# A change to a kernel

A Trainium2 kernel in Tile. Each change is traced through the code before it is run; then its result is given, and at the end why.

## The inputs

From the reference program:

~~~python
D_MODEL = 1024
BATCH = 1
SEQ = 256
DEPTH = 2
MLSTM_INNER = 2 * D_MODEL
MLSTM_HEADS = 4
MLSTM_HEAD_DIM = MLSTM_INNER // MLSTM_HEADS
MLSTM_CONV = 4
QKV_BLOCK = 4
MLSTM_CHUNK = 128
S5_GROUP = 16
S5_GROUPS = D_MODEL // S5_GROUP
S5_STATE = 64
S5_CHUNK = 128
DT_MIN = 0.001
DT_MAX = 0.1
D_FF = 2816
N_EXPERTS = 8
TOP_K = 2
N_EVEN = (DEPTH + 1) // 2
N_ODD = DEPTH // 2
DEEPNORM_ALPHA = (2 * DEPTH) ** 0.25
DEEPNORM_BETA = (8 * DEPTH) ** -0.25
LN_EPS = 1e-5
GRID_W = 64
CTX_LEN = 256
N_MIXERS = 3
EPS = 1e-6
ROPE_BASE = 10000.0
Q_BLOCK = 128
N_MOD = 6
MLA_HEADS = 8
MLA_NOPE = 128
MLA_ROPE = 64
MLA_V = 128
MLA_Q_RANK = 384
MLA_KV_RANK = 256
HG_HEADS = 8
HG_DK = D_MODEL // HG_HEADS
HG_DV = D_MODEL // HG_HEADS
HG_CHUNK = 64
DF_HEADS = 8
DF_DQK = D_MODEL // (2 * DF_HEADS)
DF_DV = 2 * DF_DQK
D_FF_2 = -(-(8 * D_MODEL) // (3 * 256)) * 256
N_MLA = (DEPTH + N_MIXERS - 1) // N_MIXERS
N_HG = (DEPTH + N_MIXERS - 2) // N_MIXERS
N_DF = DEPTH // N_MIXERS
def setup_inputs(seed=0):
    out = dict(first_inputs(seed))
    for name, value in second_inputs(seed + 1).items():
        if name != "x":
            out[name + "_2"] = value
    return out
def setup_inputs(seed=0):
    import zlib
    import numpy as np
    out = dict(_drawn_inputs(seed))
    spreads = {}
    factors = {'ada_b': 3.279,
     'ln_mix_g': 2.729,
     'ln_mix_b': 2.83,
     'ln_ffn_g': 2.924,
     'ln_ffn_b': 2.824,
     'mlstm_conv_b': 6.962,
     'mlstm_norm_w': 8.0,
     'mlstm_skip': 8.0,
     's5_lambda_re': 64.0,
     's5_lambda_im': 40.512,
     's5_b_re': 64.0,
     's5_b_im': 64.0,
     's5_c_re': 46.016,
     's5_c_im': 64.0,
     's5_log_dt': 55.424,
     's5_b_glu': 6.132,
     'norm1_w_2': 7.053,
     'norm2_w_2': 6.452,
     'mla_q_norm_w_2': 8.0,
     'mla_kv_norm_w_2': 8.0,
     'mla_qn_w_2': 8.0,
     'mla_qr_w_2': 8.0,
     'mla_kn_w_2': 8.0,
     'mla_kr_w_2': 8.0,
     'hg_o_norm_w_2': 27.082}
    for name, (base, spread) in spreads.items():
        noise = np.random.default_rng([zlib.crc32(name.encode()), seed]).standard_normal(out[name].shape)
        drawn = base * np.exp(spread * noise) if base else spread * noise
        out[name] = jnp.asarray(drawn.astype(out[name].dtype))
    for name, factor in factors.items():
        out[name] = (out[name] * factor).astype(out[name].dtype)
    return out
~~~

## The kernel

This version passes the check below. Parts that the changes do not touch are left out, as marked.

~~~python
import math
from contextlib import ExitStack
import numpy as np
import concourse.bass as bass
import concourse.tile as tile
from concourse import mybir
F32 = mybir.dt.float32
FR = mybir.dt.float32r
I32 = mybir.dt.int32
U32 = mybir.dt.uint32
AF = mybir.ActivationFunctionType
OP = mybir.AluOpType
AX = mybir.AxisListType
PSUM = bass.MemoryType.PSUM
P = 128
D = 1024
T = 256
NT = 2
KD = 8
FF = 2816
KF = 22
NE = 8
# ... lines 23 to 47 left out
        self.parts, self.at, self.n = [], {}, 0
# ... lines 49 to 53 left out
        self.at[name] = (self.n, f.shape[1], a.shape[0], a.shape[1:])
# ... lines 55 to 65 left out
def _c_mlstm(g):
# ... lines 67 to 82 left out
    oh = np.zeros((4, 4, P), f)
    for h in range(4):
        oh[h, h] = 1.0
# ... lines 86 to 209 left out
class Ring:
    def __init__(self, K, pre, raw, half, dma):
        self.K, self.pre, self.raw, self.half, self.dma = K, pre, raw, half, dma
        self.more, self.n = None, 0
    def load(self, src, shape):
        K = self.K
# ... lines 216 to 225 left out
    def split(self, src, shape):
        K = self.K
        h = K.wp.tile([P] + list(shape), FR, name=self.pre + "wh", tag=self.pre + "wh", bufs=self.half)
        l = K.wp.tile([P] + list(shape), FR, name=self.pre + "wl", tag=self.pre + "wl", bufs=self.half)
        K.split(h, l, src)
        return h, l
class Kern:
    def __init__(self, tc, A, cats, ctx):
# ... lines 234 to 237 left out
        self.xp = ctx.enter_context(tc.tile_pool(name="xp", bufs=1))
        self.rp = ctx.enter_context(tc.tile_pool(name="rp", bufs=1))
        self.dp = ctx.enter_context(tc.tile_pool(name="dp", bufs=1, space=bass.MemoryType.DRAM))
        self.ps = ctx.enter_context(tc.tile_pool(name="ps", bufs=1, space=PSUM))
        self.ring = Ring(self, "", 3, 3, self.nc.sync)
# ... lines 243 to 247 left out
        self.C = self.load_cat("cst", self.cp, self.nc.sync)
# ... lines 249 to 259 left out
    def psum(self, name="mm", bufs=None):
        return self.ps.tile([P, 512], F32, name=name, tag="mm", bufs=self.n_ps)
    def split(self, h, l, src):
        self.nc.scalar.copy(h, src)
        self.nc.vector.tensor_sub(l, src, h.bitcast(F32))
# ... lines 265 to 270 left out
        V = self.nc.vector
        t = pool.tile([P, n], I32, name="rq_t", tag="rq_t", bufs=2)
        V.tensor_scalar(t, v.bitcast(I32), 1, None, op0=OP.logical_shift_right)
# ... lines 274 to 303 left out
    def flush(self):
        while self.later:
            self.tick()
# ... lines 307 to 319 left out
    def lin_xs(self, units, Xh, Xl, kt, nt, evac, n=512):
        ps = [self.psum() for _ in range(nt)]
        k = 0
        for src, per in units:
            raw = self.ring.load(src, [per, n])
            step = max(1, 1024 // n)
            for a in range(0, per, step):
                b = min(per, a + step)
                h, l = self.ring.split(raw[:, a:b], [b - a, n])
                for kk in range(b - a):
                    for t in range(nt):
                        ts = slice(t * P, (t + 1) * P)
# ... lines 332 to 337 left out
    def acc_xs(self, src, Xh, Xl, ps, first, last, per=4):
        raw = self.ring.load(src, [per, 512])
        for a in range(0, per, 2):
            h, l = self.ring.split(raw[:, a:a + 2], [2, 512])
            for kk in range(2):
                k = a + kk
                for t, p in enumerate(ps):
                    ts = slice(t * P, (t + 1) * P)
                    self.mm3(p, Xh[:, k, ts], Xl[:, k, ts], h[:, kk], l[:, kk], first and k == 0, last and k == per - 1)
        self.tick()
    def affine_T(self, srcs, G, B, dh, dl=None):
        nc = self.nc
        for kk in range(0, KD, 2):
            p = self.psum("tp")
            for j in range(2):
                for t in range(NT):
                    nc.tensor.transpose(p[:, j * T + t * P:j * T + (t + 1) * P],
                                        srcs[t][:, (kk + j) * P:(kk + j + 1) * P], self.C["ident"])
            self.affine_split(p, kk, G, B, dh, dl)
    def affine_split(self, p, kk, G, B, dh, dl=None, w=T):
# ... lines 358 to 386 left out
        self.mods, self.gates, self.ada_fin, self.ada_store = {}, {}, [], []
        self.ada_todo = [(l, ch, hf) for l in range(4) for ch in range(6) for hf in range(2)]
    def ada_pump(self, n):
        nc = self.nc
        for _ in range(min(n, len(self.ada_todo))):
# ... lines 392 to 401 left out
            acc = self.xp.tile([P, 512], F32, name="ada_acc", tag="ada_acc", bufs=2)
# ... lines 403 to 407 left out
    def ada_finish(self):
# ... lines 409 to 412 left out
        l, ch, hf, c0, w, acc = self.ada_fin.pop(0)
# ... lines 414 to 424 left out
        if hf == 0:
            self.gates[l, ch] = self.dp.tile([w, D], F32, name=f"gate{l}{ch}")
# ... lines 427 to 429 left out
        bt = self.xp.tile([2, 512], F32, name="ada_bt", tag="ada_bt", bufs=1)
# ... lines 431 to 449 left out
        V = self.nc.vector
# ... lines 451 to 462 left out
    def stats(self, n=2):
        return self.xp.tile([P, NT, n, 6], F32, name="st", tag="st", bufs=2)
# ... lines 465 to 471 left out
        V = nc.vector
# ... lines 473 to 480 left out
    def ln_affine(self, x, st, g, b):
        V, S, Po = self.nc.vector, self.nc.scalar, self.nc.gpsimd
# ... lines 483 to 489 left out
        own = [(0, halves[0]), (0, halves[1]), (1, halves[0])]
# ... lines 491 to 505 left out
    def xtile(self, name):
        return self.xp.tile([P, NT, D], F32, name=name, tag="x", bufs=2)
    def uT(self):
        h = self.xp.tile([P, KD, T], FR, name="uTh", tag="uTh", bufs=1)
        l = self.xp.tile([P, KD, T], FR, name="uTl", tag="uTl", bufs=1)
        return h, l
# ... lines 512 to 518 left out
    def mlstm(self, start, evac_out, before_out):
        nc, tc, A, C = self.nc, self.tc, self.A, self.C
        V, S, Te = nc.vector, nc.scalar, nc.tensor
        with ExitStack() as st:
            mp = st.enter_context(tc.tile_pool(name="ml", bufs=1))
# ... lines 524 to 531 left out
            def gate_maps():
                G = mp.tile([P, 32, 32], F32, name="G")
                V.memset(G, 0.0)
                for i, n in enumerate("qkv"):
                    wg = mp.tile([P, 16, 4, 8], F32, name="wg", tag="hn", bufs=2)
# ... lines 537 to 546 left out
            uh, ul = start()
            xm = mp.tile([P, 16, T], F32, name="xm")
            xc = mp.tile([P, 16, T], F32, name="xc")
            for u in range(8):
# ... lines 551 to 564 left out
                if u == 2:
                    G = gate_maps()
# ... lines 567 to 579 left out
            a, mx, on = ip, fp, e
# ... lines 581 to 595 left out
            for t in range(NT):
                ts = slice(t * P, (t + 1) * P)
# ... lines 598 to 601 left out
            acc = [[self.psum("acc") for _ in range(NT)] for _ in range(2)]
# ... lines 603 to 684 left out
            def turned(h):
# ... lines 686 to 688 left out
                for t in range(NT):
                    ts = slice(t * P, (t + 1) * P)
# ... lines 691 to 723 left out
    def swiglu(self, uh, ul, w13, w2, w2t, evac_out):
        nc, tc = self.nc, self.tc
        with ExitStack() as st:
            fp = st.enter_context(tc.tile_pool(name="ff", bufs=1))
            acc = [[self.psum("acc") for _ in range(NT)] for _ in range(2)]
# ... lines 729 to 756 left out
        V, S = nc.vector, nc.scalar
        k = cos
        V.tensor_scalar(k, ph, 1.0 / (2 * math.pi), 12582912.0, op0=OP.mult, op1=OP.add)
        V.tensor_scalar(k, k, 12582912.0, None, op0=OP.subtract)
# ... lines 761 to 764 left out
        S.activation(cos, cos, AF.Sin, bias=self.halfpi, scale=-1.0)
        S.activation(sin, ph, AF.Sin)
    def s5_prep(self, sp, tp):
        V, S = self.nc.vector, self.nc.scalar
        self.K5 = self.load_cat("cs5c", sp)
        K = self.load_cat("cs5", tp)
# ... lines 771 to 774 left out
        def t32(name):
            return tp.tile([P, 32], F32, name=name)
# ... lines 777 to 794 left out
        kk = tp.tile([P, 6, 32], F32, name="kk")
# ... lines 796 to 799 left out
        V.tensor_tensor(den, den, t0, op=OP.add)
# ... lines 801 to 803 left out
        V.tensor_tensor(t0, t0, t1, op=OP.add)
        V.tensor_tensor(kr, t0, den, op=OP.mult)
        V.tensor_tensor(t0, pi[:, 1], K["lr"], op=OP.mult)
        V.tensor_tensor(t1, am, K["li"], op=OP.mult)
        V.tensor_tensor(t0, t0, t1, op=OP.subtract)
        V.tensor_tensor(ki, t0, den, op=OP.mult)
# ... lines 810 to 819 left out
        V.tensor_scalar(th4, th, 4.0, None, op0=OP.mult)
# ... lines 821 to 825 left out
        tiles = {}
# ... lines 827 to 840 left out
    def s5_weights(self, i):
        nc, C, K, sp = self.nc, self.C, self.K5, self.sp
        V, S, Te = nc.vector, nc.scalar, nc.tensor
# ... lines 844 to 856 left out
        for g in range(2):
            q = slice(64 * g, 64 * g + 64)
            V.tensor_tensor(e["Cr"][q, :, :, g], m[0][q], m[1][q], op=OP.subtract)
            V.scalar_tensor_tensor(e["Ci"][q, :, :, g], m[2][q], -1.0, m[3][q], op0=OP.mult, op1=OP.subtract)
        Win = sp.tile([P, 2, 4, P], F32, name="Win", bufs=2)
        for c, nm in ((0, "Er"), (1, "Ei")):
            p = self.psum("Win")
            for j in range(4):
                Te.transpose(p[:, j * P:(j + 1) * P], e[nm][:, j].rearrange("p s g h -> p (s g h)"), C["ident"])
            nc.any.tensor_copy(Win[:, c], p.rearrange("p (j s) -> p j s", j=4))
        p = self.psum("L")
        for c, (el, er) in enumerate((("Er", "Cr"), ("Ei", "Ci"))):
            for j in range(4):
                for s in range(4):
                    w = P - 32 * s
                    Te.matmul(p[32 * s:32 * s + 32, j * P + 32 * s:(j + 1) * P],
# ... lines 873 to 875 left out
                              skip_group_check=True)
        pv = p.rearrange("p (j s) -> p j s", j=4)
        for s in range(4):
            q = slice(32 * s, 32 * s + 32)
            nc.any.tensor_copy(e["L"][q, :, 32 * s:], pv[q, :, 32 * s:])
        for j in range(4):
            V.scalar_tensor_tensor(e["L"][:, j], C["ident"], K["d4"][:, 4 * i + j:4 * i + j + 1], e["L"][:, j],
                                   op0=OP.mult, op1=OP.add)
        return e, Win
    def s5(self, n, G, B, after_u):
        nc, tc = self.nc, self.tc
        V, S, Te, Po = nc.vector, nc.scalar, nc.tensor, nc.gpsimd
        mg, pr, pi, qr, qi, bb, cs, sn = self.p5
        with ExitStack() as st:
            sp = self.s5c = st.enter_context(tc.tile_pool(name="s5", bufs=1))
            w5 = self.w5
            uT = self.xp.tile([P, KD, T], F32, name="u5T", tag="uTh", bufs=1)
            self.affine_T([n[:, t] for t in range(NT)], G, B, uT)
            U4 = sp.tile([P, 32, 64], F32, name="U4")
            uv = uT.rearrange("p i (c s) -> p i s c", s=4)
# ... lines 896 to 900 left out
            Y = uT.rearrange("p i (r c) -> p (i r) c", r=4)
            Zs, Xs = {}, {}
            def inputs(i):
                Win = w5[i][1]
                js = slice(4 * i, 4 * i + 4)
# ... lines 906 to 911 left out
                cb_ = cs[:, None, js].to_broadcast([P, 2, 4, 64])
                sb_ = sn[:, None, js].to_broadcast([P, 2, 4, 64])
# ... lines 914 to 918 left out
                Po.tensor_tensor(ta[:, 1], ta[:, 1], tb[:, 0], op=OP.subtract)
                Zs[i] = ta, cb_, sb_
            def states(i):
# ... lines 922 to 924 left out
                for c in range(2):
                    for j in range(4):
                        V.tensor_tensor_scan(z[:, c, j], mg[:, 4, 4 * i + j:4 * i + j + 1].to_broadcast([P, 64]), ta[:, c, j],
                                             0.0, op0=OP.mult, op1=OP.add)
                X = ta
                V.tensor_tensor(tb, z, sb_, op=OP.mult)
                V.tensor_tensor(z, z, cb_, op=OP.mult)
                Po.tensor_tensor(X[:, 0], z[:, 0], tb[:, 1], op=OP.subtract)
                Po.tensor_tensor(X[:, 1], z[:, 1], tb[:, 0], op=OP.add)
                Xs[i] = X
            inputs(0)
            for i in range(8):
                e = w5[i][0]
                js = slice(4 * i, 4 * i + 4)
# ... lines 939 to 943 left out
                for j in range(4):
                    Te.matmul(pY[:, j * 64:(j + 1) * 64], lhsT=e["L"][:, j], rhs=U4[:, 4 * i + j],
                              start=(j == 0), stop=False, skip_group_check=True)
                for c, er in enumerate(("Cr", "Ci")):
                    for j in range(4):
                        Te.matmul(pY[:, j * 64 + 1:(j + 1) * 64], lhsT=e[er][:, j, 1:5].rearrange("p m g h -> p (m g h)"),
                                  rhs=Xs[i][:, c, j, 0:63], start=False, stop=(c == 1), skip_group_check=True)
# ... lines 951 to 960 left out
            gh, gl = self.uT()
            for i in range(0, 8, 4):
                self.split(gh[:, i:i + 4], gl[:, i:i + 4], gT[:, i:i + 4])
        return gh, gl
    def glu(self, gh, gl, evac_out):
        nc, A = self.nc, self.A
        V, S = nc.vector, nc.scalar
# ... lines 968 to 972 left out
        for c in range(4):
            def ev(t, p, c=c):
                f = slice(256 * c, 256 * c + 256)
                sg = gp.tile([P, 256], F32, name="glu_g")
                V.tensor_tensor(sg, p[:, 256:], bg[:, f], op=OP.add)
                S.activation(sg, sg, AF.Sigmoid)
                vl = gp.tile([P, 256], F32, name="glu_v")
                V.tensor_tensor(vl, p[:, :256], bv[:, f], op=OP.add)
                V.tensor_tensor(vl, vl, sg, op=OP.mult)
                evac_out(t, f, vl)
            self.lin_xs([(A["glu"][c, kh], 4) for kh in range(2)], gh, gl, KD, NT, ev)
            self.ada_pump(1)
            if c < 2:
                self.side()
        st.close()
    def moe(self, n, G, B, after_u, acc, meanwhile, gate, st):
        nc, tc, A, C = self.nc, self.tc, self.A, self.C
        V, S, Te, Po = nc.vector, nc.scalar, nc.tensor, nc.gpsimd
# ... lines 991 to 1021 stand in the diff
            c1 = mp.tile(sq, F32, name="c1")
            c2 = mp.tile(sq, F32, name="c2")
            V.tensor_tensor(c2, a, b, op=OP.is_equal)
            V.tensor_tensor(c1, a, b, op=OP.is_gt)
            V.tensor_tensor(c2, c2, K["lower"][:, None].to_broadcast(sq), op=OP.mult)
            V.tensor_tensor(c1, c1, c2, op=OP.add)
            rk = mp.tile([P, NT, NE], F32, name="rk")
            V.reduce_sum(rk, c1, axis=AX.X)
            sel = mp.tile([P, NT, NE], F32, name="sel")
            V.tensor_scalar(sel, rk, 2.0, None, op0=OP.is_lt)
            self.side()
            p = self.psum("pos")
            Te.matmul(p[:, 0:8], lhsT=K["before"], rhs=sel[:, 0], start=True, stop=True)
            Te.matmul(p[:, 8:16], lhsT=C["ones"], rhs=sel[:, 0], start=True, stop=False)
            Te.matmul(p[:, 8:16], lhsT=K["before"], rhs=sel[:, 1], start=False, stop=True)
            Te.matmul(p[:, 16:24], lhsT=C["ones"], rhs=sel[:, 0], start=True, stop=False)
# ... lines 1038 to 1064 stand in the diff
                for t in range(NT):
                    for j in range(n):
                        e = e0 + j
                        V.tensor_scalar(oh[:, t, j], K["slot"], ps[:, t, e:e + 1], sel[:, t, e:e + 1],
                                        op0=OP.is_equal, op1=OP.mult)
                return oh
            def gather(oh, n, own):
                w = n * P
                xh, xl = own_x() if own else self.uT()
                for kk in range(0, KD, 2):
                    p = self.psum("gx")
                    for j in range(2):
                        k = kk + j
                        for t in range(NT):
                            for c, src in enumerate((th_, tl_)):
                                Te.matmul(p[:, j * T:j * T + w], lhsT=src[:, t, k * P:(k + 1) * P],
                                          rhs=oh[:, t, :n].rearrange("p a b -> p (a b)"),
                                          start=(t == 0 and c == 0), stop=(t == 1 and c == 1))
                    self.affine_split(p, kk, G, B, xh, xl, w)
                return xh, xl
            def routes(e, oh, j):
                o32 = oh[:, :, j].bitcast(F32)
                p = self.psum("ge")
                for t in range(NT):
                    Te.matmul(p[:, 0:NE], lhsT=o32[:, t], rhs=gt[:, t], start=(t == 0), stop=(t == 1))
                for t in range(NT):
                    Te.transpose(p[:, (1 + t) * P:(2 + t) * P], o32[:, t], C["ident"])
                ge = mp.tile([P, NE], F32, name="ge", tag="ge", bufs=4)
                V.tensor_copy(ge, p[:, :NE])
                ot = mp.tile([P, NT, P], FR, name="ot", tag="ot", bufs=4)
                nc.any.tensor_copy(ot, p[:, P:3 * P])
                return ge[:, e:e + 1], ot
            def output(ys, ge, ot, g=None):
# ... lines 1098 to 1104 stand in the diff
                    S.activation(yh[:, hf], ys[hf], AF.Copy, scale=ge)
                    V.scalar_tensor_tensor(yl[:, hf], ys[hf], ge, yh[:, hf].bitcast(F32), op0=OP.mult, op1=OP.subtract)
                def back():
                    for hf in range(2):
                        f = slice(512 * hf, 512 * hf + 512)
                        for t in range(NT):
                            q = self.psum("sc")
                            Te.matmul(q, lhsT=ot[:, t], rhs=yh[:, hf], start=True, stop=False)
                            Te.matmul(q, lhsT=ot[:, t], rhs=yl[:, hf], start=False, stop=True)
                            V.tensor_tensor(acc[:, t, f], acc[:, t, f], q, op=OP.add)
                            if g is not None:
                                V.bn_stats(st[:, t, hf], acc[:, t, f])
                self.defer(back)
            def expert(e, xh, xl, route, ahead, gf=None):
                ge, ot = route
                ys = []
                def down(g, hh, hl, per):
                    if g == 0:
                        ys.extend(self.psum("ys") for _ in range(2))
                    for hf in range(2):
                        src = A["m2"][e, hf, g] if per == 4 else A["m2t"][e, hf, 0]
                        self.acc_xs(src, hh, hl, ys[hf:hf + 1], g == 0, per < 4, per)
                    if per < 4:
                        output(ys, ge, ot, gf)
                for c in range(11):
                    g, i = c // 2, c % 2
                    if i == 0:
                        hh = mp.tile([P, 4, P], FR, name="mhh", tag="mhh", bufs=3)
                        hl = mp.tile([P, 4, P], FR, name="mhl", tag="mhl", bufs=3)
                    def ev(t, p, i=i, hh=hh, hl=hl):
                        sg = mp.tile([P, 256], F32, name="msg", tag="msg", bufs=2)
                        S.activation(sg, p[:, :256], AF.Silu)
                        V.tensor_tensor(sg, sg, p[:, 256:], op=OP.mult)
                        def turn():
                            q = self.psum("mT")
                            for a in range(2):
                                Te.transpose(q[:, a * P:(a + 1) * P], sg[:, a * P:(a + 1) * P], C["ident"])
                            self.split(hh[:, 2 * i:2 * i + 2], hl[:, 2 * i:2 * i + 2],
                                       q[:, :T].rearrange("p (a b) -> p a b", a=2))
                        self.defer(turn)
                    self.lin_xs([(A["m13"][e, c, kh], 4) for kh in range(2)], xh, xl, KD, 1, ev)
                    if i == 1 or c == 10:
# ... lines 1147 to 1175 stand in the diff
                gf = gate()
                def rest():
                    for t in range(NT):
                        S.mul(n[:, t], n[:, t], ALPHA)
                        for f in (slice(0, 512), slice(512, D)):
                            Po.tensor_tensor(acc[:, t, f], acc[:, t, f], gf[:, f], op=OP.mult)
                            Po.tensor_tensor(acc[:, t, f], acc[:, t, f], n[:, t, f], op=OP.add)
                expert(e, xh, xl, route[e], {4: rest}, gf)
            self.flush()
            self.ring.more = None
    def rms(self, ss, w, n, pool):
        v = pool.tile([P, w], F32, name="rm_v", tag="rm_v", bufs=2)
        self.nc.vector.tensor_scalar(v, ss, 1.0 / n, RMS_EPS, op0=OP.mult, op1=OP.add)
        return self.rsqrt(v, w, pool)
    def squares(self):
        return self.xp.tile([P, NT, 2], F32, name="sq2", tag="sq2", bufs=4)
    def square(self, ms, x, t, hf):
        s = slice(hf * 512, (hf + 1) * 512)
        self.nc.scalar.activation(self.junk(), x[:, t, s], AF.Square, scale=D ** -0.5, accum_out=ms[:, t, hf:hf + 1])
    def junk(self):
        return self.xp.tile([P, 512], F32, name="junk", tag="aft", bufs=2)
    def rms_rows(self, ys):
        nc = self.nc
        V, S = nc.vector, nc.scalar
        n = NT * len(ys)
        ms = self.xp.tile([P, 4], F32, name="ms", tag="ms", bufs=2)[:, :n]
# ... lines 1202 to 1208 left out
        z = self.rms(ms, n, 1.0, self.xp)
# ... lines 1210 to 1212 left out
    def rms_mod_T(self, *ys):
# ... lines 1214 to 1216 left out
        for (_, G, sh, uh, ul, _), u in zip(ys, us):
            self.affine_T(u, G, sh, uh, ul)
    def add_gated(self, x, gate, sq=None):
        nc = self.nc
        def ev(t, hf, p):
            s = slice(hf * 512, (hf + 1) * 512)
            tmp = self.xp.tile([P, 512], F32, name="gtd", tag="ada_acc", bufs=2)
# ... lines 1224 to 1229 left out
    def mla_tiles(self, pool, s):
        d = {n: pool.tile([P, k, T], FR, name=n + s) for n, k in (("qh", 3), ("ql", 3), ("kh", 2), ("kl", 2))}
# ... lines 1232 to 1235 left out
    def mla_in(self, xh, xl, d, rope):
        nc, A, C = self.nc, self.A, self.C
        V, S, Te = nc.vector, nc.scalar, nc.tensor
        pa = [self.psum("pa") for _ in range(NT)]
        pb = [self.psum("pb") for _ in range(NT)]
        for g in range(4):
            raw = self.ring.load(A["a_in"][g], [2, 704])
            for kk in range(2):
                h, l = self.ring.split(raw[:, kk], [704])
                kx = 2 * g + kk
                for t in range(NT):
                    ts = slice(t * P, (t + 1) * P)
                    self.mm3(pa[t][:, :384], xh[:, kx, ts], xl[:, kx, ts], h[:, :384], l[:, :384], kx == 0, kx == 7)
                    self.mm3(pb[t][:, :320], xh[:, kx, ts], xl[:, kx, ts], h[:, 384:], l[:, 384:], kx == 0, kx == 7)
# ... lines 1250 to 1253 left out
        wr = self.row("wr")[:, :768]
        nc.gpsimd.dma_start(wr, A["a_norm"])
        ss = self.xp.tile([P, NT, 3], F32, name="ss3", tag="ss3", bufs=2)
# ... lines 1257 to 1261 left out
        z = self.rms(ss.rearrange("p t i -> p (t i)"), 6, 1.0, self.xp)
        for t, cn in enumerate(cns):
            for i, (src, n, off) in enumerate(parts[t]):
                ro = 704 if i == 2 else off
                V.scalar_tensor_tensor(cn[:, off:off + n], src, z[:, 3 * t + i:3 * t + i + 1], wr[:, ro:ro + n],
                                       op0=OP.mult, op1=OP.mult)
        yield
        for t, cn in enumerate(cns):
            ts = slice(t * P, (t + 1) * P)
            p = self.psum("cT")
            for i in range(3):
                Te.transpose(p[:, i * P:(i + 1) * P], cn[:, i * P:(i + 1) * P], C["ident"])
            self.split(d["qh"][:, :, ts], d["ql"][:, :, ts], p[:, :384].rearrange("p (k t) -> p k t", k=3))
            p = self.psum("cT")
            for i in range(2):
                Te.transpose(p[:, i * P:(i + 1) * P], cn[:, 384 + i * P:384 + (i + 1) * P], C["ident"])
            self.split(d["kh"][:, :, ts], d["kl"][:, :, ts], p[:, :256].rearrange("p (k t) -> p k t", k=2))
            kr = cn[:, 640:704]
            kd = self.xp.tile([P, 2, 64], F32, name="kd", tag="kd", bufs=2)
            if rope:
                K = self.KA
# ... lines 1283 to 1289 left out
            Te.transpose(p[:, 384:512], kd.rearrange("p a b -> p (a b)"), C["ident"])
            nc.any.tensor_copy(d["krE"][0:64, ts], p[0:64, 384:512])
            nc.any.tensor_copy(d["krO"][64:128, ts], p[64:128, 384:512])
    def mla_stream(self, d, keys, pool, o, rope, proj):
        nc, A, C, K = self.nc, self.A, self.C, self.KA
        V, S, Te, Po = nc.vector, nc.scalar, nc.tensor, nc.gpsimd
        G = {}
        def product(slab, kt, w, sh, sl):
            raw = self.ring.load(slab, [kt, w])
            ps = [self.psum("u") for _ in range(NT)]
            for a in range(0, kt, 2):
                b = min(kt, a + 2)
                h, l = self.ring.split(raw[:, a:b], [b - a, w])
                for k in range(a, b):
                    for t in range(NT):
                        ts = slice(t * P, (t + 1) * P)
                        self.mm3(ps[t][:, :w], sh[:, k, ts], sl[:, k, ts], h[:, k - a], l[:, k - a], k == 0, k == kt - 1)
# ... lines 1307 to 1371 left out
        def scores(p, j):
# ... lines 1373 to 1380 left out
            for t in range(NT):
                ts = slice(t * P, (t + 1) * P)
# ... lines 1383 to 1395 left out
            def turn():
                pt = pool.tile([P, 4, T], F32, name="pt", tag="pt", bufs=2)
                for t in range(NT):
                    ts = slice(t * P, (t + 1) * P)
# ... lines 1400 to 1403 left out
                def out():
# ... lines 1405 to 1408 left out
                    oh, ol = o(h)
# ... lines 1410 to 1441 left out
    def mla_begin(self, ap):
# ... lines 1443 to 1455 left out
        own = lambda p: (knc[:, 2 * p:2 * p + 2], vc[:, :, T * p:T * p + T])
# ... lines 1457 to 1474 left out
    def mla_layer(self, x, ap):
        G, sh = self.gain(0, 0, 0)
        uh, ul = self.uT()
# ... lines 1478 to 1483 left out
        oh, ol = self.uT()
        kv = {}
        def own(p):
# ... lines 1487 to 1489 left out
        add = []
# ... lines 1491 to 1505 left out
    def ffn_both(self, ll, lc):
        nc, A = self.nc, self.A
        V, S = nc.vector, nc.scalar
        w13, w2, w2t = A["g130"], A["g20"], A["g2t0"]
        x, xc = ll[0], lc[0]
        with ExitStack() as st:
            fp = st.enter_context(self.tc.tile_pool(name="fb", bufs=1))
            xh = fp.tile([P, KD, 2 * T], FR, name="xbh")
            xl = fp.tile([P, KD, 2 * T], FR, name="xbl")
# ... lines 1515 to 1522 left out
            acc = fp.tile([P, 4, D], F32, name="acc")
            def down(g, hh, hl, per):
                for hf in range(2):
# ... lines 1526 to 1528 left out
                    for a in range(0, per, 2):
                        h, l = self.ring.split(raw[:, a:a + 2], [2, 512])
                        for k in range(a, a + 2):
                            for t, p in enumerate(ps):
                                ts = slice(t * P, (t + 1) * P)
                                self.mm3(p, hh[:, k, ts], hl[:, k, ts], h[:, k - a], l[:, k - a], k == 0, k == per - 1)
                    self.tick()
                    for t, p in enumerate(ps):
                        a, gt, y = acc[:, t, s], gs[t // 2][:, s], (xc, x)[t // 2][:, t % 2, s]
# ... lines 1538 to 1573 left out
        nc, K = self.nc, self.KH
        V, S = nc.vector, nc.scalar
# ... lines 1576 to 1579 left out
        S.activation(e, e, AF.Exp, scale=-1.0)
        V.tensor_scalar(r, e, 1.0, None, op0=OP.add)
        V.reciprocal(r, r)
        V.tensor_tensor(e, e, r, op=OP.mult)
        V.tensor_scalar(m, d, 0.0, None, op0=OP.is_gt)
        V.tensor_tensor(d, r, e, op=OP.subtract)
        V.tensor_tensor(m, m, d, op=OP.mult)
        V.tensor_tensor(lb, e, m, op=OP.add)
        V.tensor_tensor(om, r, m, op=OP.subtract)
        self.lb, self.om = lb, om
    def hg_gates(self, p, dr, g, k, f):
        V, S = self.nc.vector, self.nc.scalar
        S.activation(f, p, AF.Sigmoid)
        S.activation(k, p, AF.Sigmoid, scale=-1.0)
# ... lines 1594 to 1598 left out
    def hg_units(self, g, X, Xc, hp, G):
        nc, C, A = self.nc, self.C, self.A
        V, S, Te = nc.vector, nc.scalar, nc.tensor
        def two(name, bufs=2):
# ... lines 1603 to 1614 left out
        def values():
# ... lines 1616 to 1623 left out
            for p, (xh, xl) in zip(ps, (Xc, X)):
                for t in range(NT):
                    ts = slice(t * P, (t + 1) * P)
# ... lines 1627 to 1659 left out
                    St = G["S", dr] = hp.tile([P, 2, P], F32, name="St", tag=f"St{dr}", bufs=2)
# ... lines 1661 to 1684 left out
    def hg_group(self, g, hp, G, hTh, hTl):
        nc, C, K = self.nc, self.C, self.KH
        V, S, Te, Po = nc.vector, nc.scalar, nc.tensor, nc.gpsimd
        def two(name, bufs=1):
# ... lines 1689 to 1741 left out
        for t in range(NT):
            ts = slice(t * P, (t + 1) * P)
            for h in range(2):
# ... lines 1745 to 1747 left out
                Te.matmul(o, lhsT=Ff[:, h, ts], rhs=G["S", 0][:, h], start=False, stop=False)
                Te.matmul(o, lhsT=Fb[:, h, ts], rhs=G["S", 1][:, h], start=False, stop=True)
# ... lines 1750 to 1752 left out
        V.reduce_sum(s4, sq.rearrange("p (h d) -> p h d", h=4), axis=AX.X)
        z = self.rms(s4, 4, float(P), hp)
        on = hp.tile([P, 4, P], F32, name="on", tag="hon", bufs=1)
        V.tensor_tensor(on, p.rearrange("p (h d) -> p h d", h=4), z[:, :, None].to_broadcast([P, 4, P]), op=OP.mult)
        yield
        p = self.psum("oT")
        for i in range(4):
            Te.transpose(p[:, i * P:(i + 1) * P], on[:, i], C["ident"])
        ho = hp.tile([P, 2, T], F32, name="ho", tag="hsq", bufs=1)
        V.scalar_tensor_tensor(ho, p.rearrange("p (h t) -> p h t", h=2), K["onw"], sg, op0=OP.mult, op1=OP.mult)
        self.split(hTh, hTl, ho)
        yield
    def hg_layer(self, ll, lc):
# ... lines 1766 to 1768 left out
        with ExitStack() as st:
# ... lines 1770 to 1772 left out
            ch = hp.tile([P, KD, T], FR, name="cTh")
            cl = hp.tile([P, KD, T], FR, name="cTl")
            uh, ul = self.uT()
            x = ll[0]
            self.rms_mod_T((lc[0], Gc, shc, ch, cl, lc[1]), (x, Gl, shl, uh, ul, ll[1]))
# ... lines 1778 to 1783 left out
            for g in range(4):
                units += self.hg_units(g, (uh, ul), (ch, cl), hp, Gs[g])
# ... lines 1786 to 1788 left out
            def out(g, hh, hl, add=add):
                raw = self.ring.load(A["h_o"][g], [2, 2, 512])
                for hf in range(2):
                    h, l = self.ring.split(raw[:, hf], [2, 512])
                    ps = [self.psum() for _ in range(NT)]
                    for k in range(2):
                        for t, p in enumerate(ps):
                            ts = slice(t * P, (t + 1) * P)
                            self.mm3(p, hh[:, k, ts], hl[:, k, ts], h[:, k], l[:, k], k == 0, k == 1)
# ... lines 1798 to 1800 left out
            for g in range(4):
                hT = [hp.tile([P, 2, T], FR, name=n, tag=n, bufs=2) for n in ("hoh", "hol")]
# ... lines 1803 to 1809 left out
            self.flush()
            out(*last, add_last)
        G, sh = self.gain(1, 3, 0)
        gl = self.gate(3, 5)
        uh, ul = self.uT()
        self.rms_mod_T((x, G, sh, uh, ul, sq))
        self.swiglu(uh, ul, A["g131"], A["g21"], A["g2t1"], self.add_gated(x, gl))
    def run(self):
# ... lines 1818 to 1821 left out
        def start():
# ... lines 1823 to 1825 left out
            uh, ul = self.uT()
            self.affine_T([x[:, t] for t in range(NT)], sc, sh, uh, ul)
            return uh, ul
# ... lines 1829 to 1833 left out
        G, B = self.fold(0, 3, 0)
        lg, lb = self.row_load(A["lnr"][0, 0]), self.row_load(A["lnr"][0, 1])
        uh, ul = self.uT()
        self.affine_T([r[:, t] for t in range(NT)], G, B, uh, ul)
        self.affine(r, lg, lb)
# ... lines 1839 to 1842 left out
        sp = s5s.enter_context(self.tc.tile_pool(name="s5w", bufs=1))
        st = self.stats()
        with self.tc.tile_pool(name="s5t", bufs=1) as tp:
            self.swiglu(uh, ul, A["f13"], A["f2"], A["f2t"], lambda t, hf, p: self.resid(r2, x, t, hf, p, gf, st))
            self.ln_finish(r2, st)
            self.s5_prep(sp, tp)
        lg, lb = self.row_load(A["lnr"][0, 2]), self.row_load(A["lnr"][0, 3])
        G, B = self.fold(1, 0, 1)
# ... lines 1851 to 1857 left out
        st4 = self.xp.tile([P, NT, 4, 6], F32, name="st4")
        gh, gl = self.s5(x, G, B, lambda: self.affine(x, lg, lb))
# ... lines 1860 to 1863 left out
        def context():
            G, sh = self.gain(0, 0, 1)
            yield
            self.rms_rows([(H["x"], H["u"], None)])
            yield
            self.affine_T(H["u"], G, sh, *H["uT"])
            yield from self.mla_in(*H["uT"], self.mla_d[0], False)
        self.beside = context()
        with self.tc.tile_pool(name="ctx", bufs=1) as cp:
            H["x"] = cp.tile([P, NT, D], F32, name="ctx")
            H["u"] = [self.row("u") for _ in range(NT)]
            nc.scalar.dma_start(H["x"], A["ctx"].rearrange("(t p) d -> p t d", p=P))
            self.glu(gh, gl, evac)
            self.ln_finish(r, st4)
        G, B = self.fold(1, 3, 2)
        def keep():
# ... lines 1880 to 1885 stand in the diff
        ap = ms.enter_context(self.tc.tile_pool(name="mla", bufs=1))
        self.beside = self.mla_begin(ap)
        self.side(2)
        self.ln_affine(x, st, lg2, lb2)
        self.side()
        both = self.mla_layer(x, ap)
        ms.close()
        both = self.ffn_both(*both)
        self.hg_layer(*both)
        return x
def build(tc, A, cats, out):
    with ExitStack() as ctx:
        K = Kern(tc, A, cats, ctx)
        x = K.run()
        K.nc.sync.dma_start(out.rearrange("(t p) d -> p t d", p=P), x)
def kernel(**inputs):
# ... lines 1902 to 1905 left out
    A = {n: nc.dram_tensor(n, a.shape, F32, kind="ExternalInput").ap() for n, a in arrays.items()}
# ... lines 1907 to 1911 left out
~~~

## The check

Each version is built for the chip and then run in the instruction-level simulator with its race detector on. The run must end, and the outputs must be finite and agree with the reference within bounds. A version can fail by a data race, a semaphore race, a deadlock, NaN or inf, wrong values, a read of memory that it has not written, or a refusal by the build. The simulator fills memory that was never written with NaN and refuses most reads of bytes that still belong to an earlier tile. Tile gives a tile its slot at its first write; tiles of one tag take their slots in the order in which the code first writes them, while other ready work may be reordered; a deadlock over slots is found when the kernel is built. The race detector takes semaphore waits and drains, with what follows from them, as order. Queue order serves between TensorE's matmuls and transposes, except in the row-tile case below; on another engine it does not order a compute instruction's write after an earlier compute instruction's read, whatever the distance. It also counts as data races, when nothing orders them, two engines on one PSUM bank and 32-partition quadrant, reads included; two matmuls from different row tiles of one tiling mode into one bank and quadrant; and two Pool instructions in which different Q7 cores both read or both write the same 16 partitions, the cores being counted from each operand's start partition. A wait on an engine's compute instruction covers its earlier compute instructions. Most reads of SBUF or PSUM bytes last written under another tensor's name are refused, padding included.

## Change 1, to the kernel above

~~~diff
--- before.py
+++ after.py
@@ -991,31 +991,37 @@
         with ExitStack() as es:
             mp = es.enter_context(tc.tile_pool(name="moe", bufs=1))
             K = self.load_cat("cmoe", mp)
+            self.ring.more = mp, 2
             th_ = mp.tile([P, NT, D], FR, name="u_h")
             tl_ = mp.tile([P, NT, D], FR, name="u_l")
-            uh, ul = self.uT()
             def own_x():
                 return [mp.tile([P, KD, T], FR, name=n_, tag=n_, bufs=1) for n_ in ("xh", "xl")]
             meanwhile(*own_x())
+            wg = mp.tile([P, KD, NE], F32, name="wg")
+            V.tensor_tensor(wg, K["wr"], G[:, :, None].to_broadcast([P, KD, NE]), op=OP.mult)
+            p = self.psum("lg")
+            lg2 = p[:, :16].rearrange("p (t e) -> p t e", t=NT)
+            for k in range(KD):
+                Te.matmul(lg2, lhsT=B[:, k:k + 1].to_broadcast([P, P]),
+                          rhs=K["wr"][:, k, None].to_broadcast([P, NT, NE]), start=(k == 0), stop=False, skip_group_check=True)
             self.side()
-            self.affine_T([n[:, t] for t in range(NT)], G, B, uh, ul)
+            nT = self.xp.tile([P, KD, T], F32, name="nT", tag="uTh", bufs=1)
+            for kk in range(0, KD, 2):
+                q = self.psum("tp")
+                for j in range(2):
+                    for t in range(NT):
+                        Te.transpose(q[:, j * T + t * P:j * T + (t + 1) * P], n[:, t, (kk + j) * P:(kk + j + 1) * P], C["ident"])
+                nc.any.tensor_copy(nT[:, kk:kk + 2], q.rearrange("p (k t) -> p k t", k=2))
             self.side()
-            wr = mp.tile([P, KD, 2, NE], FR, name="wr")
-            self.split(wr[:, :, 0], wr[:, :, 1], K["wr"])
-            p = self.psum("lg")
             for k in range(KD):
                 for t in range(NT):
-                    ts = slice(t * P, (t + 1) * P)
-                    o = 24 * t
-                    Te.matmul(p[:, o:o + 16], lhsT=uh[:, k, ts], rhs=wr[:, k].rearrange("p a e -> p (a e)"),
-                              start=(k == t == 0), stop=(k == KD - 1), skip_group_check=True)
-                    Te.matmul(p[:, o + 16:o + 24], lhsT=ul[:, k, ts], rhs=wr[:, k, 0], start=False, stop=(k == KD - 1),
+                    Te.matmul(lg2[:, t], lhsT=nT[:, k, t * P:(t + 1) * P], rhs=wg[:, k], start=False, stop=(k == KD - 1),
                               skip_group_check=True)
             for t in range(NT):
                 self.split(th_[:, t], tl_[:, t], n[:, t])
             after_u()
             lg = mp.tile([P, NT, NE], F32, name="lg")
-            V.reduce_sum(lg, p[:, :48].rearrange("p (t c e) -> p t e c", t=NT, c=3), axis=AX.X)
+            V.tensor_copy(lg, lg2)
             sq = [P, NT, NE, NE]
             a = lg[:, :, None, :].to_broadcast(sq)
             b = lg[:, :, :, None].to_broadcast(sq)
@@ -1038,27 +1044,6 @@
             Te.matmul(p[:, 16:24], lhsT=C["ones"], rhs=sel[:, 1], start=False, stop=True)
             pos = mp.tile([P, 3, NE], F32, name="pos")
             V.tensor_copy(pos, p[:, :24])
-            mx = mp.tile([1, 8], F32, name="mxc")
-            V.reduce_max(mx[0:1, 0:1], pos[0:1, 2], axis=AX.X)
-            mxi = mp.tile([1, 1], I32, name="mxi")
-            V.tensor_copy(mxi, mx[0:1, 0:1])
-            is0 = mp.tile([P, 2, NT, NE], F32, name="is0")
-            V.tensor_scalar(is0[:, 0], rk, 0.0, None, op0=OP.is_equal)
-            V.tensor_scalar(is0[:, 1], rk, 1.0, None, op0=OP.is_equal)
-            x8 = mp.tile([P, 2, NT, NE], F32, name="x8")
-            for i in range(2):
-                V.tensor_tensor(x8[:, i], is0[:, i], lg, op=OP.mult)
-            tv = mp.tile([P, 4, NT], F32, name="tv")
-            V.reduce_sum(tv[:, 0:2], x8, axis=AX.X)
-            V.tensor_tensor(tv[:, 2], tv[:, 1], tv[:, 0], op=OP.subtract)
-            S.activation(tv[:, 2], tv[:, 2], AF.Exp)
-            V.tensor_scalar(tv[:, 3], tv[:, 2], 1.0, None, op0=OP.add)
-            V.reciprocal(tv[:, 0], tv[:, 3])
-            V.tensor_tensor(tv[:, 1], tv[:, 2], tv[:, 0], op=OP.mult)
-            gt = mp.tile([P, NT, NE], F32, name="gt")
-            for i in range(2):
-                V.tensor_tensor(x8[:, i], is0[:, i], tv[:, i, :, None].to_broadcast([P, NT, NE]), op=OP.mult)
-            V.tensor_tensor(gt, x8[:, 0], x8[:, 1], op=OP.add)
             def places(b, e0, n):
                 oh = mp.tile([P, NT, 2, P], FR, name="oh", tag="oh", bufs=1)
                 ps = pos if not b else pos1
@@ -1098,7 +1083,7 @@
                 yh, yl = (mp.tile([P, 2, 512], FR, name=n_, tag=n_, bufs=1) for n_ in ("yh", "yl"))
                 for hf in range(2):
                     if g is not None:
-                        y = mp.tile([P, 512], F32, name="yg", tag="oh", bufs=1)
+                        y = self.junk()
                         V.scalar_tensor_tensor(y, ys[hf], ge, g[:, 512 * hf:512 * hf + 512], op0=OP.mult, op1=OP.mult)
                         self.split(yh[:, hf], yl[:, hf], y)
                         continue
@@ -1147,29 +1132,55 @@
                         self.defer(lambda g=g, hh=hh, hl=hl, per=2 + 2 * i: down(g, hh, hl, per), 2)
                     if c in ahead:
                         ahead[c]()
-            V.memset(acc, 0.0)
-            pos1 = mp.tile([P, NT, NE], F32, name="pos1")
-            V.tensor_scalar(pos1, pos[:, :NT], -128.0, None, op0=OP.add)
-            over = nc.values_load(mxi[0:1, 0:1], min_val=0, max_val=T,
-                                  skip_runtime_bounds_check_because="a count of at most 256 tokens")
-            with tc.If(over > P):
-                for e in range(NE):
-                    oh = places(1, e, 1)
-                    xh, xl = gather(oh, 1, False)
-                    expert(e, xh[:, :, :P], xl[:, :, :P], routes(e, oh, 0), {})
-                    self.flush()
             pair, route = {}, {}
             def prepare(e):
                 oh = places(0, e, 2)
                 pair[e] = gather(oh, 2, e % 4 == 2)
+                if e == 0:
+                    gates()
                 for j in range(2):
                     route[e + j] = routes(e + j, oh, j)
+            gt = mp.tile([P, NT, NE], F32, name="gt")
+            def gates():
+                is0 = mp.tile([P, 2, NT, NE], F32, name="is0")
+                V.tensor_scalar(is0[:, 0], rk, 0.0, None, op0=OP.is_equal)
+                V.tensor_scalar(is0[:, 1], rk, 1.0, None, op0=OP.is_equal)
+                x8 = mp.tile([P, 2, NT, NE], F32, name="x8")
+                for i in range(2):
+                    V.tensor_tensor(x8[:, i], is0[:, i], lg, op=OP.mult)
+                tv = mp.tile([P, 4, NT], F32, name="tv")
+                V.reduce_sum(tv[:, 0:2], x8, axis=AX.X)
+                V.tensor_tensor(tv[:, 2], tv[:, 1], tv[:, 0], op=OP.subtract)
+                S.activation(tv[:, 2], tv[:, 2], AF.Exp)
+                V.tensor_scalar(tv[:, 3], tv[:, 2], 1.0, None, op0=OP.add)
+                V.reciprocal(tv[:, 0], tv[:, 3])
+                V.tensor_tensor(tv[:, 1], tv[:, 2], tv[:, 0], op=OP.mult)
+                for i in range(2):
+                    V.tensor_tensor(x8[:, i], is0[:, i], tv[:, i, :, None].to_broadcast([P, NT, NE]), op=OP.mult)
+                V.tensor_tensor(gt, x8[:, 0], x8[:, 1], op=OP.add)
             prepare(0)
+            pos1 = mp.tile([P, NT, NE], F32, name="pos1")
+            V.tensor_scalar(pos1, pos[:, :NT], -128.0, None, op0=OP.add)
+            mx = mp.tile([1, 8], F32, name="mxc")
+            V.reduce_max(mx[0:1, 0:1], pos[0:1, 2], axis=AX.X)
+            mxi = mp.tile([1, 1], I32, name="mxi")
+            V.tensor_copy(mxi, mx[0:1, 0:1])
+            def second():
+                over = nc.values_load(mxi[0:1, 0:1], min_val=0, max_val=T,
+                                      skip_runtime_bounds_check_because="a count of at most 256 tokens")
+                with tc.If(over > P):
+                    for e in range(NE):
+                        oh = places(1, e, 1)
+                        xh, xl = gather(oh, 1, False)
+                        expert(e, xh[:, :, :P], xl[:, :, :P], routes(e, oh, 0), {})
+                        self.flush()
             self.side(100)
-            self.ring.more = mp, 2
             for e in range(NE):
                 s = slice(e % 2 * P, e % 2 * P + P)
                 xh, xl = (a[:, :, s] for a in pair[e - e % 2])
+                if e == 3:
+                    self.flush()
+                    second()
                 if e + 1 < NE:
                     expert(e, xh, xl, route[e], {3: lambda: prepare(e + 1)} if e % 2 else {})
                     continue
@@ -1880,6 +1891,7 @@
             lg1, lb1 = self.row_load(A["lnr"][1, 0]), self.row_load(A["lnr"][1, 1])
             self.affine(r, lg1, lb1)
         x = self.xtile("acc")
+        self.nc.gpsimd.memset(x, 0.0)
         st = self.stats()
         self.moe(r, G, B, keep, x, lambda *uT: H.update(uT=uT), lambda: self.gate(1, 5), st)
         lg2, lb2 = self.row_load(A["lnr"][1, 2]), self.row_load(A["lnr"][1, 3])
~~~

### Trace

1. Hunks in order.
- a: `self.ring.more = mp, 2` moves to the top of `moe`. `uh, ul = self.uT()` and `affine_T` go. New: `wg`, PSUM view `lg2`, bias matmuls, `nT` on tag `uTh`, `tp` transposes, fp32 logits matmuls, `tensor_copy(lg, lg2)`.
- b: `mx`, `mxi` and the gate block leave their place after `pos`.
- c: `y` moves from tag `oh` to `junk()`, tag `aft`, bufs 2.
- d: `V.memset(acc)` goes. `gates()` runs inside `prepare(0)`. `pos1`, `mx`, `mxi` follow it. The `If` becomes `second()`, called at e == 3.
- e: `gpsimd.memset(x, 0.0)` is added in `run`.

2. Bias matmuls: are the operands legal? `affine_split` applies G and B to transposed chunks, so both read as [P, KD], one value per feature. `lhsT=B[:, k:k+1].to_broadcast([P, P])` is fp32 with K=128, M=128 and free step 0. `rhs` is [P, 2, 8] with step 0 on t, so N=16. Dim 0 of both steps one row, as the Trainium skill, "SBUF — State Buffer", requires. On a zero column step for fp32 weights the Trainium skill does not say. The memory in which `fold` leaves B is in lines left out. The output is fp32 PSUM, 64 bytes of one bank. No stated rule is broken, and a refusal stays possible.

3. Does the shared bank accumulate correctly? At k=0 `start=True` clears the bits of the bank on 4 quadrants and writes columns 0..15. At k=1..7 the matmuls add. Columns 8t+e then hold sum over d of B[d]·wr[d,e]. The logits matmuls have `start=False`: (k=0,t=0) adds into 0..7, (k=0,t=1) into 8..15, and so on to (7,1). The transposes between them write `q`, separate `mm` tiles, and two live tiles have separate banks. By the Trainium skill, "PSUM — Partial Sum Buffer", clearing touches only the bank of the output, so the bits of `p` survive. `skip_group_check=True` stands on both loops.

4. Is the value the same? Old: sum over d of (n·G+B)[d]·wr[d,e]. New: n[d]·(wr[d,e]·G[d]) plus the bias of step 3. `wg` is [P,8,8], and `G[:, :, None]` broadcasts over e. For `nT`: kk=0 puts chunk 0 in columns 0..255 and chunk 1 in 256..511, with token t·128 inside each. `"p (k t) -> p k t", k=2` gives [P,2,256] into `nT[:, 0:2]`. kk=6 fills 6:8, so all 8 chunks are written. Both operands are F32. The sums agree up to rounding, which could change a rank only at a near tie.

5. Is `n` read before `after_u()` rewrites it? The transposes stand before `after_u()` in the code, where `affine_T` stood, so Tile records the write-after-read on `r`. Bias and G are applied once.

6. Can PSUM slots run out while `lg` is held? `p` is now first written before `self.side()` and released at `tensor_copy(lg, lg2)`. Meanwhile `context()` resumes. Counting resumptions: two in `glu` (gain, `rms_rows`), the first in `moe` runs `affine_T` and enters `mla_in`; the `cT` part runs in a later one, after the printed `yield`. `pa` and `pb` take 4 banks, and the printed scaling into `cn` reads them before that `yield`. With `lg` that is 5 live tiles. `tp` and `cT` tiles are freed by their copies, which do not depend on `lg`. `n_ps`, and any further `yield` in lines 1250 to 1261, are left out. The printed `glu`-free case of `swiglu` holds 4 `acc` banks and still allocates more, so `n_ps` is at least 5. `ffn_both` and `expert` do not fix it further. With 5 or more slots the printed sequence makes progress.

7. Tag `uTh`, bufs 1. `nT` is 8·256·4 = 8192 bytes, the size of `uTh`. The earlier holder `gh` is last read in `glu`. The side work uses `H["uT"]`, tags `xh`/`xl`. The next holder is `pair[0]`, after the logits matmuls have read `nT`. The chain of releases runs forward.

8. Does `second()` at e == 3 take a slot still needed? `prepare(0)`: `0 % 4 == 2` is false, so `uT`, read by experts 0 and 1. `prepare(2)` runs in expert 1 at c=3 on `own_x`, read by experts 2 and 3. At e=3 `flush` drains expert 2. Inside the `If`, `gather(oh, 1, False)` takes `uT`, whose holder `pair[0]` finished with expert 1. `prepare(4)` comes later, in expert 3 at c=3. `pair[2]` on `xh`/`xl` is untouched by the `If`.

9. Tags `ge` and `ot`, bufs 4. Routes 0..3 take four slots. At the `If`, routes 0, 1, 2 are fully read: `ge` in `output`, `ot` in `back`, all issued by the `flush`. Route 3 stays live across the block, since expert 3 reads it afterwards. Inside, each of 8 trips takes one `ge` and one `ot` and ends in `flush`, so one slot at a time suffices and three are free. Slots come from a free pool, so the live one is not demanded. `oh` (bufs 1) of `prepare(2)` was last read by `routes(3, oh, 1)`, before the block. PSUM, `mhh`, `msg`, `yh` holders are all drained by the `flush`.

10. Who writes the moved names before their reads? `gt` is written by `gates()` before `routes(0)`. It reads `rk` and `lg`, both written earlier. `pos1` and `mxi` are written after `prepare(0)`, ahead of `second()`, and `places(0, ...)` picks `pos` without evaluating `pos1`. The `gather` with n=1 writes columns :128, and `expert` reads `[:, :, :P]`. `xh` is not rebound by `second`, which has its own locals.

11. `acc` zeroing. The Pool memset covers [128,2,1024] fp32 in SBUF, one operand from partition 0, so each Q7 core keeps its own 16 partitions. `keep` writes `r`, not `x`. The first read is `V.tensor_tensor(acc...)` in `back`, a cross-engine dependency that Tile waits on. The overflow adds now fall between experts 2 and 3, still before `rest` multiplies by `gf` at e=7, so the sum is unchanged whether or not the branch is taken.

12. `y = self.junk()`. Trips hf=0,1 take two [P,512] slots. Each is written by VectorE, read by `split`, then released. The write precedes the reads under the same tile. Other `aft` users in this span are left out; the printed one, `square`, only writes.

13. `ring.more`. It now applies to the loads of `mla_in` and inside the `If`. The body of `load` is left out. Space in `mp` falls by `wr` (512 bytes) and rises by `wg` (256 bytes).

14. Weighing. No printed line yields a certain fault. Ranked possibilities: a build refusal of the broadcast `lhsT`; a slot deadlock at the `If` with route 3 live, or from `ring.more`; a PSUM shortage with `lg` held. The riskiest new access is the block at e == 3 reusing `uT`, `ge` and `ot`, closed by `self.flush()` before `second()` and by `e % 4 == 2` keeping `pair[2]` on its own tags. The forecast is a pass.

Verdict before the run: it passes the check (chance of passing: 70 in 100).

### Result

The version deadlocked.

~~~text
DeadlockException: Deadlock detected!
Tile xc_22765 (needed by I-22766, InstDMACopy from kernel.py::1477) is waiting for a slot of tag 'x' of pool 'xp' (bufs=2); all of that tag's slots are held by acc_6330, r_4742.
Tile ada_bt_23647 (needed by I-23648, InstDMACopy from kernel.py::431) is waiting for a slot of tag 'ada_bt' (without tag= or offset=, a tile's tag is its name) of pool 'xp' (bufs=1); all of that tag's slots are held by ada_bt_23333.
Tile ge_9552 (needed by I-9481, BassTileConditionalBlock from kernel.py::1171) is waiting for a slot of tag 'ge' (without tag= or offset=, a tile's tag is its name) of pool 'moe' (bufs=4); only 1 of that tag's slots is held (by ge_8001), but this control-flow block can't start until as many are free as its body uses.
If the tiles on a line above must be live at the same time, raise bufs= for their tag or give some of them another tag.
  line 1920, in kernel: with tile.TileContext(nc) as tc:
~~~

## Trying a fix

The `ge` line is the root. Tag `ge` of pool `moe` has 4 slots; `ge_8001` holds 1, so 3 are free, yet the conditional block I-9481 needs as many as its body uses. The body calls `routes` 8 times, so it uses all 4. At `e == 3`, `self.flush()` has drained routes 0 to 2; `prepare(2)` wrote route 3, which expert 3 reads only after the block. Its `ot` tile, also 4 slots, has the same fault unreported. Calling `second()` at `e == 3` set it off. The `x` and `ada_bt` lines concern later instructions and likely follow. This repair leaves no `ge` or `ot` tile live across the block. Making route 3 after `second()` costs no space and keeps the gathered pair in `xh`, `xl`, tags the body does not take.

~~~diff
--- before.py
+++ after.py
@@ -1139,5 +1139,5 @@
                 if e == 0:
                     gates()
-                for j in range(2):
+                for j in range(1 if e == 2 else 2):
                     route[e + j] = routes(e + j, oh, j)
             gt = mp.tile([P, NT, NE], F32, name="gt")
@@ -1182,4 +1182,5 @@
                     self.flush()
                     second()
+                    route[3] = routes(3, places(0, 2, 2), 1)
                 if e + 1 < NE:
                     expert(e, xh, xl, route[e], {3: lambda: prepare(e + 1)} if e % 2 else {})
~~~

At the block, routes 0 to 2 are drained and route 3 does not exist, so all 4 slots of `ge` and of `ot` can be free. `places(0, 2, 2)` rebuilds the same one-hot from the kept `pos` and `sel`, and index 1 gives expert 3. No tile or space is added. The remaining risks are another tag of the body held from outside, in left-out lines, or a second fault behind this deadlock; a pass is more likely. Chance of passing: 80 in 100.

The patched version passed the check.

The run confirms that with route 3 made after `second()` the build finds no deadlock and the check passes; the patched version was not run on a chip. It cures the fault for the check. The `ot` fault was never shown separately. "No tile or space is added" is half wrong: `places(0, 2, 2)` adds one `oh` tile, in the existing slot. Given up: preparing route 3 during expert 1, and a single build of that one-hot.

## Why change 1 failed

The deciding rule comes from the message, not from a skill page: where the body of a `tc.If` allocates tiles of a tag and uses no tile of that tag written before it, the block starts only when as many of the tag's slots are free as its body uses. With 8 `routes` calls on a tag of 4 slots, the body needs all of them, and a tile whose reader is written after the block and has to wait for it closes a cycle. Before the change the same `If` stood ahead of `prepare(0)`, where no `ge` or `ot` tile was live.

On a chip. The build stops while the instructions are being ordered, so no program exists and nothing reaches a chip.

The trace in hindsight. Step 9 reached the place and closed it wrongly. It found "Route 3 stays live across the block", then wrote "one slot at a time suffices and three are free. Slots come from a free pool, so the live one is not demanded." It assumed that a `tc.If` can start once the slots for one trip are free, as straight-line code does, and no quoted line supported that. The printed code showed the count of calls, the `bufs=4` and the new position of the block. Step 14 listed a slot deadlock with route 3 live but treated it as closed by `self.flush()`, which cannot release a route whose reader is still to come.

The PSUM shortage weighed in step 6 did not show: the message names no PSUM tag. The broadcast `lhsT` and the earlier `ring.more` stand unchanged in the patched version, which passed.

To carry over. When a `tc.If` block is placed or moved, list each pool tag its body allocates and check whether a tile of that tag, written before the block, is still used after it. If so, compare the slots left free with the slots the body uses on that tag as a whole, not one trip at a time. That need cannot exceed `bufs`: the 8 `routes` calls need 4 slots here, and the patched version, which leaves all 4 free, builds.
